# A change to a kernel

A Trainium2 kernel in Tile. Each change is traced through the code before it is run; then its result is given, and at the end why.

## The inputs

From the reference program:

~~~python
D_MODEL = 1024
BATCH = 1
SEQ = 512
DEPTH = 2
N_EVEN = (DEPTH + 1) // 2
N_ODD = DEPTH // 2
RMS_EPS = 1e-6
A_HEADS = 8
A_KV_HEADS = 2
A_HEAD_DIM = 64
A_WINDOW = 128
B_HEADS = 4
B_KEY_DIM = 64
B_VAL_DIM = 128
B_GATE_RANK = 16
B_GATE_TAU = 16.0
B_CHUNK = 64
C_HEADS = 8
C_HEAD_DIM = 128
C_BLOCK = 256
C_TOPK = 3
C_ROW_BLOCK = 128
REL_BUCKETS = 32
REL_MAX_DIST = 128
REL_HEADS = 8
MOE_GROUPS = 4
MOE_EXPERTS_PER_GROUP = 8
MOE_EXPERTS = MOE_GROUPS * MOE_EXPERTS_PER_GROUP
MOE_TOPK = 2
MOE_HIDDEN = 512
MOE_ROW_BLOCK = 128
EVEN_SPLITS = (A_HEADS * A_HEAD_DIM, A_KV_HEADS * A_HEAD_DIM, A_KV_HEADS * A_HEAD_DIM,
               B_HEADS * B_KEY_DIM, B_HEADS * B_KEY_DIM, B_HEADS * B_VAL_DIM,
               B_HEADS * B_VAL_DIM, B_GATE_RANK)
EVEN_IN = sum(EVEN_SPLITS)
EVEN_MIX = A_HEADS * A_HEAD_DIM + B_HEADS * B_VAL_DIM
ODD_MIX = C_HEADS * C_HEAD_DIM
kernel_name = 'hybrid_swa_gla_moba_hmoe_block'
_drawn_inputs = setup_inputs
def setup_inputs(seed: int = 0) -> dict:
    key = jax.random.key(seed)
    ks = iter(jax.random.split(key, 32))
    D = D_MODEL
    def nrm(shape, s):
        return jax.random.normal(next(ks), shape, jnp.float32) * s
    return {
        'x': nrm((BATCH, SEQ, D), 1.0),
        'c': nrm((BATCH, D), 1.0),
        'rel_bias': nrm((REL_BUCKETS, REL_HEADS), 0.5),
        'ada_w': nrm((DEPTH, D, 6 * D), 0.5 * D ** -0.5),
        'ada_b': nrm((DEPTH, 6 * D), 0.02),
        'norm1_w': 1.0 + nrm((DEPTH, D), 0.05),
        'norm2_w': 1.0 + nrm((DEPTH, D), 0.05),
        'even_w_in': nrm((N_EVEN, D, EVEN_IN), D ** -0.5),
        'even_w_out': nrm((N_EVEN, EVEN_MIX, D), EVEN_MIX ** -0.5),
        'a_q_norm': 1.0 + nrm((N_EVEN, A_HEAD_DIM), 0.05),
        'a_k_norm': 1.0 + nrm((N_EVEN, A_HEAD_DIM), 0.05),
        'a_sinks': nrm((N_EVEN, A_HEADS), 0.5),
        'b_gate_up': nrm((N_EVEN, B_GATE_RANK, B_HEADS * B_KEY_DIM), B_GATE_RANK ** -0.5),
        'b_gate_bias': nrm((N_EVEN, B_HEADS * B_KEY_DIM), 0.1),
        'b_out_norm': 1.0 + nrm((N_EVEN, B_VAL_DIM), 0.05),
        'odd_w_in': nrm((N_ODD, D, 3 * ODD_MIX), D ** -0.5),
        'odd_w_out': nrm((N_ODD, ODD_MIX, D), ODD_MIX ** -0.5),
        'c_q_norm': 1.0 + nrm((N_ODD, C_HEAD_DIM), 0.05),
        'c_k_norm': 1.0 + nrm((N_ODD, C_HEAD_DIM), 0.05),
        'moe_w_group': nrm((DEPTH, D, MOE_GROUPS), D ** -0.5),
        'moe_b_group': nrm((DEPTH, MOE_GROUPS), 0.01),
        'moe_w_expert': nrm((DEPTH, D, MOE_EXPERTS), D ** -0.5),
        'moe_b_expert': nrm((DEPTH, MOE_EXPERTS), 0.01),
        'moe_w1': nrm((DEPTH, MOE_EXPERTS, D, MOE_HIDDEN), D ** -0.5),
        'moe_w3': nrm((DEPTH, MOE_EXPERTS, D, MOE_HIDDEN), D ** -0.5),
        'moe_w2': nrm((DEPTH, MOE_EXPERTS, MOE_HIDDEN, D), MOE_HIDDEN ** -0.5),
    }
def setup_inputs(seed=0):
    import zlib
    import numpy as np
    out = dict(_drawn_inputs(seed))
    spreads = {}
    factors = {'a_q_norm': 8.0,
     'a_k_norm': 7.074,
     'a_sinks': 46.208,
     'b_gate_bias': 4.244,
     'b_out_norm': 4.119,
     'c_q_norm': 8.0,
     'c_k_norm': 8.0,
     'moe_b_group': 8.0,
     'moe_b_expert': 7.882}
    for name, (base, spread) in spreads.items():
        noise = np.random.default_rng([zlib.crc32(name.encode()), seed]).standard_normal(out[name].shape)
        drawn = base * np.exp(spread * noise) if base else spread * noise
        out[name] = jnp.asarray(drawn.astype(out[name].dtype))
    for name, factor in factors.items():
        out[name] = (out[name] * factor).astype(out[name].dtype)
    return out
~~~

## The kernel

This version passes the check below. Parts that the changes do not touch are left out, as marked.

~~~python
from contextlib import ExitStack
from collections import deque
from itertools import chain, cycle
import concourse.bass as bass
import concourse.tile as tile
from concourse import mybir
from concourse._compat import with_exitstack
F32 = mybir.dt.float32
F32R = mybir.dt.float32r
BF16 = mybir.dt.bfloat16
I32 = mybir.dt.int32
AF = mybir.ActivationFunctionType
OP = mybir.AluOpType
# ... lines 14 to 16 left out
P = 128
D = 1024
T = 512
KT = D // P
NT = T // P
E = 32
WIN = 64
# ... lines 24 to 26 left out
class Ring:
# ... lines 28 to 33 left out
    def add(self, tiles, kind):
        for t in tiles:
            self.free.append((t, kind))
        self.pump()
# ... lines 38 to 52 left out
    def get(self, key):
        self.pump()
        return self.loaded[key][0]
# ... lines 56 to 59 left out
def tile_hybrid_block(ctx, tc, a, out):
    nc = tc.nc
    V, S, G, PE, SP = nc.vector, nc.scalar, nc.gpsimd, nc.tensor, nc.sync
    def pool(stack, name, bufs=1, side="left", space=None):
# ... lines 64 to 76 left out
    toknum = cst.tile([P, NT, 2], F32R, name="toknum")
# ... lines 78 to 102 left out
    g2r = cst.tile([P, 512], F32, name="g2r")
# ... lines 104 to 132 left out
    NK = 6
# ... lines 134 to 177 left out
        S.activation(y, t, AF.Exp, scale=-0.5)
# ... lines 179 to 181 left out
        V.scalar_tensor_tensor(r, t, 1.5, y, op0=OP.add, op1=OP.mult)
# ... lines 183 to 211 left out
    def ada_finish(tmp, ps):
        while ada_end:
            lm, j = ada_end.popleft()
            acc, brow = acc_of[lm, j]
            if j in (2, 5):
                p = None
                for h in range(2):
                    hs = slice(512 * h, 512 * h + 512)
# ... lines 220 to 242 left out
    def ada_step(tmp, ps, n=1):
        for _ in range(n):
# ... lines 245 to 271 left out
    for l in range(2):
        s1, s2 = "left", "right"
        tiles = ((0, 1, 2, 3), (3, 2, 1, 0))[l]
        with ExitStack() as att:
# ... lines 276 to 282 left out
            g1_of.append(com.tile([P, D], F32, name="g1"))
# ... lines 284 to 289 left out
            def tiles_first(first, high, low):
# ... lines 291 to 294 left out
                for i in range(NT * first):
                    low(i, slice(128 * i, 128 * i + 128))
            def proj_tok(key, n_ada):
                banks = [ppP.tile([P, 512], F32, name="pp") for _ in range(NT)]
                for k in range(KT):
                    hi, lo = split_w(ring.get((key, k // 4)).rearrange("p (k c) -> p k c", k=4)[:, k % 4, :],
                                     V if key == ("o", 0, 0) and k < 2 else G)
                    tiles_first(k < KT - 1, lambda i, ts: (
                        PE.matmul(banks[i], hTh[:, k, ts], hi, start=(k == 0), stop=False),
                        PE.matmul(banks[i], hTl[:, k, ts], hi, start=False, stop=False)),
                        lambda i, ts: PE.matmul(banks[i], hTh[:, k, ts], lo, start=False, stop=(k == KT - 1)))
# ... lines 306 to 308 left out
                return banks
            def proj_T(get, m, n_ada):
                bank = ppP.tile([P, 512], F32, name="pp")
                for q in range(2):
                    hi = com.tile([P, 4, 128], F32R, name="whi", bufs=2)
                    lo = com.tile([P, 4, 128], F32R, name="wlo", bufs=2)
                    src = get(q)
                    S.copy(hi[:, :, 0:m], src)
                    G.tensor_tensor(lo[:, :, 0:m], src, hi[:, :, 0:m].bitcast(F32), OP.subtract)
                    for kk in range(4):
                        k = 4 * q + kk
                        PE.matmul(bank[0:m], hi[:, kk, 0:m], hTh[:, k, :], start=(k == 0), stop=False)
                        PE.matmul(bank[0:m], hi[:, kk, 0:m], hTl[:, k, :], start=False, stop=False)
                        PE.matmul(bank[0:m], lo[:, kk, 0:m], hTh[:, k, :], start=False, stop=(k == KT - 1))
                    ada_step(com, ppA, n_ada)
                return bank
            def head_norm(src, nh, hd, dst):
                sq = com.tile([P, 512], F32, name="sq", bufs=2)
                S.activation(sq[:, 0:nh * hd], src, AF.Square)
# ... lines 328 to 330 left out
                V.tensor_tensor(dst, src.rearrange("p (h d) -> p h d", h=nh),
                                r.unsqueeze(2).broadcast_to([P, nh, hd]), OP.mult)
            def fetch_raw(bank):
                raw = com.tile([P, 512], F32, name="raw", bufs=2)
                S.copy(raw, bank)
                return raw
            if l == 0:
                per = pool(att, "per0", side=s1)
                oAh = per.tile([P, 4, T], F32R, name="oAh")
                oAl = per.tile([P, 4, T], F32R, name="oAl")
                vb = per.tile([P, NT, 512], F32, name="vb")
                kbT = per.tile([P, 2, T], F32, name="kbT")
                qbT = per.tile([P, 2, T], F32, name="qbT")
# ... lines 344 to 346 left out
            else:
                qkp = pool(att, "qk1", side=s2)
                per = pool(att, "per1", side=s1)
                qg1 = qkp.tile([P, 4, T], F32, name="qg1")
                kg1 = qkp.tile([P, 4, T], F32, name="kg1")
                oA = [per.tile([P, 4, T], F32R, name=f"o{n}") for n in ("Ah", "Al")]
                strip1 = per.tile([P, 4, 256], F32, name="strip1")
            with ExitStack() as ln:
                tmp = pool(ln, f"lnt{l}", side=s1)
                if l == 0:
                    rowsb = tmp.tile([45, P], F32, name="rowsb")
                    SP.dma_start(rowsb, a["ROWS"])
                    SP.dma_start(cf, a["CF"][:, 0:552])
                    condb = tmp.tile([P, KT, 32], F32, name="condb")
                    quart = tmp.tile([P, 1], F32, name="quart")
                    S.dma_start(quart, a["CF"][:, 552:553])
                    adabr = tmp.tile([96, P], F32, name="adabr")
# ... lines 364 to 369 left out
                    ring.add([tmp.tile([P, 2048], F32, name=f"wT{i}") for i in range(2)], "T")
                    ring.add(slots_a, "A")
                    relb = tmp.tile([33, 8], F32, name="relb")
                    V.memset(relb, 1.0)
                    G.dma_start(relb[0:32, :], a["rel_bias"])
                    G.dma_start(wab, a["WAB"])
# ... lines 376 to 380 left out
                    S.activation(e8, cols[:, 0:8], AF.Exp, scale=-1.0)
# ... lines 382 to 391 left out
                xn = tmp.tile([P, NT, D], F32, name="xn")
# ... lines 393 to 398 left out
                with tc.high_priority():
                    r = rsqrt(sm, ss, NT, 1.0 / D, "ln")
                    for h in range(2):
                        hs = slice(512 * h, 512 * h + 512)
                        for i in range(NT):
                            if i % 2:
                                S.activation(xn[:, i, hs], x_t[:, i, hs], AF.Identity, scale=r[:, i:i + 1])
                            else:
                                V.tensor_scalar(xn[:, i, hs], x_t[:, i, hs], r[:, i:i + 1], None, op0=OP.mult)
                sc, sh = mcol[l][0], mcol[l][1]
                for k in range(KT):
                    if l == 0 and k % 2 == 0:
                        ada_cols(tmp, ppA, condb, quart, 1, k // 2)
                        ada_cols(tmp, ppA, condb, quart, 0, k // 2)
                    p = transpose_to(ppA, [xn[:, i, 128 * k:128 * k + 128] for i in range(NT)])
                    t = tmp.tile([P, T], F32, name="ht", bufs=2)
                    S.activation(hTh[:, k, :], p, AF.Identity, scale=sc[:, k:k + 1], bias=sh[:, k:k + 1])
                    if l == 0:
                        S.activation(t, p, AF.Identity, scale=sc[:, k:k + 1], bias=sh[:, k:k + 1])
                    else:
                        V.tensor_scalar(t, p, sc[:, k:k + 1], sh[:, k:k + 1], op0=OP.mult, op1=OP.add)
                    (G if k % 2 or l == 0 else V).tensor_tensor(hTl[:, k, :], t, hTh[:, k, :].bitcast(F32), OP.subtract)
                if l == 0:
                    for h in range(2):
                        hs = slice(384 * h, 384 * h + 384)
                        cb = com.tile([33, 512], F32, name="raw", bufs=2)
                        G.dma_start(cb[:, 0:384], a["CB"][:, hs])
                        p = ppA.tile([P, 512], F32, name="pa")
                        PE.matmul(p[0:8, 0:384], relb, cb[:, 0:384], start=True, stop=True)
                        vrow = com.tile([8, 512], F32, name="sq", bufs=2)
                        V.tensor_copy(vrow[:, 0:384], p[0:8, 0:384])
                        S.dma_start(vbias[:, hs], vrow[:, 0:384])
                    V.tensor_copy(trib, below)
                    V.tensor_copy(toknum, cf[:, 544:552].rearrange("p (t c) -> p t c", c=2))
            if l == 0:
                load_router(0)
                ring.drop("C")
                ring.drop("T")
# ... lines 437 to 439 left out
            def add_out(banks, i, c2, eng):
                cs = slice(512 * c2, 512 * c2 + 512)
                yt = com.tile([P, 512], F32, name="sq", bufs=2)
                V.tensor_tensor(yt, banks, g1_of[l][:, cs], OP.mult)
                eng.tensor_tensor(x_t[:, i, cs], x_t[:, i, cs], yt, OP.add)
            def out_a(c2, oh, ol):
                banks = [ppP.tile([P, 512], F32, name="pp") for _ in range(NT)]
                for k in range(4):
                    w = ring.get(("wo", l, k // 2)).rearrange("p (k c) -> p k c", k=2)[:, k % 2, :]
                    hi, lo = split_w(w[:, 512 * c2:512 * c2 + 512])
                    tiles_first(k < 3, lambda i, ts: (
                        PE.matmul(banks[i], oh[:, k, ts], hi, start=(k == 0), stop=False),
                        PE.matmul(banks[i], ol[:, k, ts], hi, start=False, stop=False)),
                        lambda i, ts: PE.matmul(banks[i], oh[:, k, ts], lo, start=False, stop=(k == 3)))
                    if c2 == 1 and k % 2 == 1:
                        ring.done(("wo", l, k // 2))
                for i in range(NT):
                    add_out(banks[i], i, c2, G)
            whf, wlf = (t_.rearrange("p k t -> p (k t)") for t_ in (hTh, hTl))
            def split_wout():
                for k in range(4):
                    w = ring.get(("wo", l, 2 + k // 2)).rearrange("p (k c) -> p k c", k=2)[:, k % 2, :]
                    hi, lo = whf[:, 1024 * k:1024 * k + 1024], wlf[:, 1024 * k:1024 * k + 1024]
                    S.copy(hi, w)
                    G.tensor_tensor(lo, w, hi.bitcast(F32), OP.subtract)
                    if k % 2 == 1:
                        ring.done(("wo", l, 2 + k // 2))
            def out_b(i, oh, ol):
                ts = slice(128 * i, 128 * i + 128)
                banks = [ppP.tile([P, 512], F32, name="pp") for _ in range(2)]
                for c2 in range(2):
                    for k in range(4):
                        cs = slice(1024 * k + 512 * c2, 1024 * k + 512 * c2 + 512)
                        for o_, wf, st_, sp_ in ((oh, whf, k == 0, False), (oh, wlf, False, False),
                                                 (ol, whf, False, k == 3)):
                            PE.matmul(banks[c2], o_[:, k, ts], wf[:, cs], start=st_, stop=sp_)
                    add_out(banks[c2], i, c2, V)
            sc2, sh2 = mcol[l][2], mcol[l][3]
            def fold_router():
                t = com.tile([P, KT, 36], F32, name="sq", bufs=2)
# ... lines 480 to 486 left out
            def norm2(tmp, i):
                ss = sm.tile([P, 1], F32, name="ss2")
                S.activation(tmp.tile([P, D], F32, name="xn2"), x_t[:, i, :], AF.Square, accum_out=ss)
                rsqrt(sm, ss, 1, 1.0 / D, "l2", out=r2[:, i:i + 1])
                xT = []
                for q in range(2):
                    t = com.tile([P, 4, 128], F32, name=("raw", ("stg", "pt")[l])[q], bufs=2 + l * q)
                    p = transpose_to(ppA, [x_t[:, i, 512 * q + 128 * k:512 * q + 128 * k + 128] for k in range(4)])
                    (V.tensor_copy, S.copy)[q](t, p.rearrange("p (k t) -> p k t", k=4))
                    xT.append(t)
                p = ppA.tile([P, 512], F32, name="pa")
                for k in range(KT):
                    PE.matmul(p[:, 0:36], xT[k // 4][:, k % 4, :], wr[:, k, :], start=(k == 0), stop=(k == KT - 1))
                V.scalar_tensor_tensor(lgt[:, i, :], p[:, 0:36], r2[:, i:i + 1], br, op0=OP.mult, op1=OP.add)
                t = com.tile([P, D], F32, name="adaacc")
                S.activation(t, x_t[:, i, :], AF.Identity, scale=r2[:, i:i + 1])
                G.dma_start(h2d[l][128 * i:128 * i + 128, :], t)
            def flip_strip(dst, kind, h0, hk):
# ... lines 505 to 507 left out
                V.tensor_tensor(dst, hk[:, :, ::-1], hk[:, :, ::-1], OP.max)
            if l == 0:
                sq_ = ExitStack()
                per2 = pool(sq_, "swq", side=s1)
                qT = per2.tile([P, 4, T], F32, name="qT")
                kT = per2.tile([P, T], F32, name="kT")
                va = per2.tile([P, NT, 128], F32, name="va")
                banks = proj_tok("kvq", 0)
                for i in range(NT):
                    ts = slice(128 * i, 128 * i + 128)
                    raw = fetch_raw(banks[i])
                    G.tensor_copy(va[:, i, :], raw[:, 128:256])
# ... lines 520 to 523 left out
                wkb = ring.get(("kb", 0)).rearrange("p (k c) -> p k c", k=8)
# ... lines 525 to 528 left out
                with ExitStack() as g1s:
# ... lines 530 to 533 left out
                    abT = gp.tile([17, T], F32, name="abT")
                    V.memset(abT, 1.0)
                    la = gp.tile([P, NT, 256], F32, name="la")
                    eb = [gp.tile([P, T], F32, name=f"eb{q}") for q in range(2)]
# ... lines 538 to 540 left out
                    for i in range(NT):
                        p = ppA.tile([P, 512], F32, name="pa")
                        PE.matmul(p[:, 0:256], abT[:, 128 * i:128 * i + 128], guprow, start=True, stop=True)
                        az = com.tile([P, 512], F32, name="sq", bufs=2)[:, 0:256]
                        S.activation(az, p[:, 0:256], AF.Abs)
                        S.activation(az, az, AF.Exp, scale=-1.0)
                        S.activation(az, az, AF.Ln, bias=1.0, scale=1.0)
                        V.scalar_tensor_tensor(la[:, i, :], p[:, 0:256], 0.0, az, op0=OP.min, op1=OP.subtract)
                    for pr in range(2):
                        p = ppA.tile([P, 512], F32, name="pa")
                        for i in range(NT):
                            PE.matmul(p[:, 128 * i:128 * i + 128], la[:, i, 128 * pr:128 * pr + 128], umat,
                                      start=True, stop=True)
                        S.activation(eb[0], p, AF.Exp, scale=1.0 / 16)
                        S.activation(eb[1], p, AF.Exp, scale=-1.0 / 16)
                        V.tensor_copy(dec[:, pr, :], eb[0].rearrange("p (c t) -> p c t", c=8)[:, :, 63])
                        V.scalar_tensor_tensor(qbT[:, pr, :], qbT[:, pr, :], 64 ** -0.5, eb[0], op0=OP.mult, op1=OP.mult)
                        V.tensor_tensor(kbT[:, pr, :], kbT[:, pr, :], eb[1], OP.mult)
                        V.tensor_tensor(kdT, kbT[:, pr, :].rearrange("p (c t) -> p c t", c=8),
                                        dec[:, pr, :].unsqueeze(2).broadcast_to([P, 8, 64]), OP.mult)
                        p = transpose_to(ppA, [kdT[:, 2 * i:2 * i + 2, :].rearrange("p c t -> p (c t)") for i in range(NT)])
                        S.copy(kd[:, :, 128 * pr:128 * pr + 128], p.rearrange("p (i d) -> p i d", i=NT))
                banks = proj_tok("qa", 1)
                for i in range(NT):
                    raw = fetch_raw(banks[i])
                    stg = com.tile([P, 4, 2, 64], F32, name="stg", bufs=2)
# ... lines 567 to 570 left out
                with ExitStack() as sw:
                    swp = pool(sw, "swa", side=s1)
                    strip = swp.tile([P, 8, 256], F32, name="strip")
                    for h0 in range(0, 8, 2):
                        hk = swp.tile([P, 2, 2, 256], F32, name="lg", bufs=3)
                        flip_strip(strip[:, h0:h0 + 2, :], 0, h0, hk[:, 0])
                    sink2 = sinkb.rearrange("p (v a b) -> p a v b", v=2, a=2)
                    def swa_a(g2, n):
                        k0 = 0 if n == 0 else 128
                        nk = 128 + k0
                        pk = [ppA.tile([P, 512], F32, name="pa") for _ in range(2)]
                        lg = swp.tile([P, 2, 2, 256], F32, name="lg", bufs=3)
# ... lines 583 to 598 left out
                        for kv in range(2):
                            for gg in range(2):
                                c4 = 2 * kv + gg
                                S.activation(lg[:, kv, gg, 0:nk], lg[:, kv, gg, 0:nk], AF.Exp,
                                             bias=m4[:, c4:c4 + 1], scale=1.0, accum_out=den[:, c4:c4 + 1])
# ... lines 604 to 614 left out
                    def swa_b(g2, n, lg):
                        nb = 1 if n == 0 else 2
                        pt = swp.tile([P, 2, 2, 256], F32, name="pt", bufs=2)
# ... lines 618 to 629 left out
                        src = po[:, 0:256].rearrange("p (g q) -> p g q", g=2)
                        S.copy(hi, src)
                        V.tensor_tensor(oAl[:, 2 * g2:2 * g2 + 2, 128 * n:128 * n + 128], src, hi.bitcast(F32),
                                        OP.subtract)
                    last = None
                    for n in range(NT):
                        for g2 in range(2):
                            lg = swa_a(g2, n)
                            if last is not None:
# ... lines 639 to 645 left out
                srb = gp.tile([P, 4, T], F32, name="srb")
                st = gp.tile([P, 8, 2, 128], F32, name="state")
                banks = proj_tok("vb", 1)
                for i in range(NT):
                    S.copy(vb[:, i, :], banks[i])
                V.memset(st[:, 0], 0.0)
                for c in range(7):
                    i, r0 = c // 2, 64 * (c % 2)
                    p = ppA.tile([P, 512], F32, name="pa")
                    for pr in range(2):
                        for hh in range(2):
                            PE.matmul(p[64 * hh:64 * hh + 64, 128 * pr:128 * pr + 128],
                                      kd[r0:r0 + 64, i, 128 * pr + 64 * hh:128 * pr + 64 * hh + 64],
                                      vb[r0:r0 + 64, i, 256 * pr + 128 * hh:256 * pr + 128 * hh + 128],
                                      start=True, stop=True, skip_group_check=True)
                    for pr in range(2):
                        V.scalar_tensor_tensor(st[:, c + 1, pr, :], st[:, c, pr, :], dec[:, pr, c:c + 1],
                                               p[:, 128 * pr:128 * pr + 128], op0=OP.mult, op1=OP.add)
                for hh in range(4):
                    def get(q, hh=hh):
                        return ring.get(("rb", q)).rearrange("p (k c) -> p k c", k=4)[:, :, 128 * hh:128 * hh + 128]
                    b = proj_T(get, 128, 0)
                    s1t = com.tile([P, 512], F32, name="sq", bufs=2)
                    S.activation(s1t, b, AF.Exp, scale=-1.0)
                    S.activation(s1t, s1t, AF.Ln, bias=1.0, scale=1.0)
                    S.activation(s1t, s1t, AF.Exp, scale=-1.0)
# ... lines 672 to 674 left out
                op_ = pool(glo, "oTB", side=s2)
                oBh = op_.tile([P, 4, T], F32R, name="oBh")
                oBl = op_.tile([P, 4, T], F32R, name="oBl")
                at_of, stg_of = {}, {}
                def gla_a(i):
                    ts = slice(128 * i, 128 * i + 128)
                    at = at_of[i] = gp.tile([P, 4, 128], F32, name="at", bufs=2)
                    pa2 = [ppA.tile([P, 512], F32, name="pa") for _ in range(2)]
                    for hh in range(4):
                        pr, od = hh // 2, hh % 2
                        PE.matmul(pa2[od][:, 128 * pr:128 * pr + 128], kbT[64 * od:64 * od + 64, pr, ts],
                                  qbT[64 * od:64 * od + 64, pr, ts], start=True, stop=True)
# ... lines 687 to 689 left out
                def gla_b(i):
                    at = at_of.pop(i)
                    stg = stg_of[i] = com.tile([P, 4, 128], F32, name="stg", bufs=2)
                    for od in range(2):
                        po = ppA.tile([P, 512], F32, name="pa")
                        for pr in range(2):
                            hh, hs = 2 * pr + od, slice(128 * pr, 128 * pr + 128)
                            PE.matmul(po[:, hs], at[:, hh, :], vb[:, i, 128 * hh:128 * hh + 128],
                                      start=True, stop=False, skip_group_check=True)
                            for r in range(2):
# ... lines 700 to 702 left out
                                PE.matmul(po[64 * r:64 * r + 64, hs],
                                          qbT[64 * od:64 * od + 64, pr, 64 * c:64 * c + 64],
                                          st[64 * od:64 * od + 64, c, pr, :], start=False, stop=True,
                                          skip_group_check=True)
                        head_norm(po[:, 0:256], 2, 128, stg[:, od::2, :])
                def gla_c(i):
                    ts = slice(128 * i, 128 * i + 128)
                    stg = stg_of.pop(i)
                    p = transpose_to(ppA, [stg[:, hh] for hh in range(4)])
                    ob = com.tile([P, 4, 128], F32, name="sq", bufs=2)
                    V.tensor_tensor(ob, p.rearrange("p (h t) -> p h t", h=4), srb[:, :, ts], OP.mult)
                    S.copy(oBh[:, :, ts], ob)
                    V.tensor_tensor(oBl[:, :, ts], ob, oBh[:, :, ts].bitcast(F32), OP.subtract)
# ... lines 716 to 746 left out
            else:
# ... lines 748 to 750 left out
                qg = [g0p.tile([P, 4, T], F32, name="qg0"), qg1]
                kg = [g0p.tile([P, 4, T], F32, name="kg0"), kg1]
                strips = [g0p.tile([P, 4, 256], F32, name="strip0"), strip1]
                oT = [oA]
                def prep_strip(g):
                    for h0 in range(0, 4, 2):
                        hk = com.tile([P, 512], F32, name="lg", bufs=3)
                        flip_strip(strips[g][:, h0:h0 + 2, :], 1, 4 * g + h0,
                                   hk.rearrange("p (h c) -> p h c", h=2))
                def qk_proj(j, g):
                    banks = proj_tok(("o", j, g), 0 if j == g == 0 else 1)
                    for i in range(NT):
                        raw = fetch_raw(banks[i])
# ... lines 764 to 766 left out
                        ts = slice(128 * i, 128 * i + 128)
# ... lines 768 to 771 left out
                def v_proj(g):
                    banks = proj_tok(("o", 2, g), 1)
                    for i in range(NT):
                        S.copy(vts[g][:, i, :], banks[i])
                def unit_a(g, i, hh):
# ... lines 777 to 779 left out
                    lg = com.tile([P, 512], F32, name="lg", bufs=3)
# ... lines 781 to 790 left out
                    S.activation(lg[:, 0:nk], lg[:, 0:nk], AF.Exp, bias=m1, scale=1.0, accum_out=dn)
# ... lines 792 to 794 left out
                def unit_b(g, i, hh, lg):
                    nk = 128 * (i + 1)
                    pt = com.tile([P, 512], F32, name="pt", bufs=3)
# ... lines 798 to 803 left out
                    ts = slice(128 * i, 128 * i + 128)
                    oh, ol = oT[g]
                    S.copy(oh[:, hh, ts], po[:, 0:128])
                    V.tensor_tensor(ol[:, hh, ts], po[:, 0:128], oh[:, hh, ts].bitcast(F32), OP.subtract)
                def units(g, i):
                    last = None
                    for hh in range(4):
                        lg = unit_a(g, i, hh)
                        if last is not None:
# ... lines 813 to 830 left out
                vts.append(g1p.tile([P, NT, 512], F32, name="vt1"))
                oB = [g1p.tile([P, 4, T], F32R, name=f"o{n}") for n in ("Bh", "Bl")]
                oT.append(oB)
# ... lines 834 to 844 left out
                norm2(l2t, 3)
                out_b(2, *oB)
                units(1, 0)
                norm2(l2t, 2)
                out_b(1, *oB)
                out_b(0, *oB)
                norm2(l2t, 1)
                norm2(l2t, 0)
                l2s.close()
        aring.drop("C")
        moe = ctx.enter_context(ExitStack())
        wB = pool(moe, f"wB{l}", side=s1)
        ring.add([wB.tile([P, 2048], F32, name=f"wB{l}_{i}") for i in range(NB)], "B")
        ring.add(slots_c, "C")
        mk_ = pool(moe, f"mk{l}", side=s1)
# ... lines 860 to 866 stand in the diff
        pick = mk_.tile([1, 2], I32, name="pick")
        with ExitStack() as rt:
            rp = pool(rt, f"rt{l}", side=s1)
            ps = pool(rt, f"rtp{l}", bufs=2, space=PSUM)
            def rtile(shape, name, dt=F32):
                return rp.tile([P] + shape, dt, name=name)
            def bc(ap, n):
                return ap.unsqueeze(2).broadcast_to([P, NT, n])
            pw = ps.tile([P, 512], F32, name="busy", bufs=1)
            for _ in range(3):
                tc.keep_in_program_order(PE.matmul(pw, ones, cf[:, 0:512], start=True, stop=True))
            def first_max(src, m, w, f, g):
                t, n = src.shape[1], src.shape[2]
                m, w, f = m[:, g], w[:, g, :], f[:, g]
                wide = [P, t, n]
                V.tensor_reduce(m, src, axis=AX.X, op=OP.max)
                V.tensor_tensor(w, src, m.unsqueeze(2).broadcast_to(wide), OP.is_equal)
# ... lines 884 to 891 left out
            for g in ((slice(0, 3), slice(3, 4)), (slice(1, 4), slice(0, 1)))[l]:
                nt = g.stop - g.start
                if nt == 1:
                    i = g.start
                    c = slice(i, i + 1)
                    def first_one(src, m, w, f, n):
                        V.scalar_tensor_tensor(w, src, m, down32[:, 0:n], op0=OP.is_equal, op1=OP.mult)
# ... lines 899 to 935 left out
            tc.keep_in_program_order(V.tensor_tensor(ge, gl_, bc(gm, 4), OP.subtract))
# ... lines 937 to 940 left out
            ex = rtile([NT], "ex")
            tc.keep_in_program_order(V.tensor_tensor(ex, v2, v1, OP.subtract))
            S.activation(ex, ex, AF.Exp)
            g_1 = rtile([NT], "g_1")
            V.tensor_scalar(g_1, ex, 1.0, None, op0=OP.add)
            V.reciprocal(g_1, g_1)
            V.tensor_tensor(g_1, g_1, pg, OP.mult)
            g_2 = rtile([NT], "g_2")
            V.tensor_tensor(g_2, g_1, ex, OP.mult)
            S.activation(fst, g_2, AF.Silu)
            V.tensor_tensor(mk1, mk1, bc(g_1, E), OP.mult)
            V.tensor_tensor(mk2, mk2, bc(g_2, E), OP.mult)
            V.tensor_tensor(gd, mk1[:, :, ::-1], mk2[:, :, ::-1], OP.add)
        ps = pool(moe, f"mps{l}", bufs=1, space=PSUM)
# ... lines 955 to 961 stand in the diff
                            rdx.unsqueeze(3).broadcast_to([P, NT, ne, WIN]), OP.is_equal)
# ... lines 963 to 980 stand in the diff
            else:
                V.tensor_scalar(dst, src, sc2[:, kk:kk + 1], sh2[:, kk:kk + 1], op0=OP.mult, op1=OP.add)
        def flip_rows(xT, q, src):
            p = bank("tr")
            for k in range(4):
                PE.transpose(p[:, 128 * k:128 * k + 128], src[:, 512 * q + 128 * k:512 * q + 128 * k + 128], ident)
            for k in range(4):
                modulate(xT[:, 4 * q + k, :], p[:, 128 * k:128 * k + 128], 4 * q + k, S)
        def flip_rows_fast(xT, q, src):
            ps_ = [bank("cmb") for _ in range(2)]
            for k in range(4):
# ... lines 992 to 1008 stand in the diff
                PE.matmul(p[64 * h:64 * h + 64, :], xT[:, k, off:off + 64], w[:, k % 2, :, 256 * h:256 * h + 256],
                          start=(k == 0), stop=(k == KT - 1), skip_group_check=True)
        def flip_hidden(gt, psn, eng=S.copy):
            p = bank(psn)
            for c2 in range(2):
                PE.transpose(p[:, 128 * c2:128 * c2 + 128], gt[:, 128 * c2:128 * c2 + 128], ident)
# ... lines 1015 to 1023 stand in the diff
                for h in range(2):
                    PE.matmul(py[64 * h:64 * h + 64, :], gT[:, kt % 2, 64 * (kt // 2):64 * (kt // 2) + 64],
# ... lines 1026 to 1051 stand in the diff
            for w in range(7):
                V.tensor_scalar(code[:, w, :], cnt, float(WIN * (w + 1)), None, op0=OP.is_gt)
                V.scalar_tensor_tensor(code[:, w, :], down32, float(32 * (6 - w)), code[:, w, :], op0=OP.add, op1=OP.mult)
                if w % 2:
                    yield
            V.tensor_scalar(w7, code.rearrange("p w e -> p (w e)"), 0.0, None, op0=OP.is_gt)
            V.tensor_reduce(n_win, w7, axis=AX.X, op=OP.add)
            yield
        def last_expert():
            m, d, has, t1, t2 = (mu.tile([P, 1], F32, name=n) for n in ("wm", "wd", "wh", "wt", "ws"))
            oh, pm = (mu.tile([P, E], F32, name=n) for n in ("woh", "wpm"))
            cf_ = code.rearrange("p w e -> p (w e)")
            V.tensor_copy(w7, cf_)
            w73 = w7.rearrange("p (w e) -> p w e", w=7)
            V.memset(w73[:, :, 0:NK], 0.0)
# ... lines 1067 to 1071 left out
            V.tensor_tensor(cf_, cf_, w7, OP.subtract)
# ... lines 1073 to 1076 left out
            V.tensor_tensor(pm, pm, oh, OP.subtract)
            V.tensor_reduce(t1, pm, axis=AX.X, op=OP.add)
            yield
            V.tensor_tensor(pm, pm, down32, OP.subtract)
# ... lines 1081 to 1087 left out
            for src, dst in ((rd, rd2), (gd, gd2)):
                V.tensor_tensor(t4, src[:, :, E - 1:E].broadcast_to([P, NT, E]), src, OP.subtract)
# ... lines 1090 to 1092 left out
                V.tensor_tensor(dst[:, :, 0:E], src, t4, OP.add)
                V.tensor_tensor(dst[:, :, E - 1], src[:, :, E - 1], su, OP.subtract)
                V.scalar_tensor_tensor(dst[:, :, E], src[:, :, E - 1], has, su, op0=OP.mult, op1=OP.subtract)
                yield
            V.tensor_tensor(t2, m, d, OP.subtract)
            V.tensor_scalar(t2, t2, 2.0, -7.0 * WIN, op0=OP.mult, op1=OP.add)
            V.tensor_scalar(rd2[:, :, E], rd2[:, :, E], t2, None, op0=OP.add)
            V.tensor_tensor(n_win, n_win, has, OP.subtract)
# ... lines 1101 to 1103 left out
        def next_window(rdw, gw):
            m, d = (mu.tile([P, 1], F32, name=n) for n in ("wm", "wd"))
            oh = mu.tile([P, E], F32, name="woh")
# ... lines 1107 to 1114 left out
            for src, dst in ((gd, gw), (rd, rdw)):
                V.tensor_tensor(t4, src, ob, OP.mult)
                V.tensor_reduce(dst, t4, axis=AX.X, op=OP.add)
            V.tensor_tensor(t4[:, 0, :], oh, down32, OP.mult)
            V.tensor_reduce(d, t4[:, 0, :], axis=AX.X, op=OP.add)
            V.tensor_tensor(m, m, d, OP.subtract)
            V.tensor_scalar(m, m, 2.0, -7.0 * WIN, op0=OP.mult, op1=OP.add)
            V.tensor_scalar(rdw, rdw, m, None, op0=OP.add)
            V.tensor_scalar(d, d, -1.0, 32.0, op0=OP.mult, op1=OP.add)
            V.tensor_scalar(d, d, 31.0, None, op0=OP.min)
            V.tensor_copy(pick[:, 0:1], d[0:1, :])
        def window():
            rdw, gw = (mu.tile([P, NT], F32, name=n) for n in ("rdw", "gw"))
            next_window(rdw, gw)
            ev = nc.values_load(pick[0:1, 0:1], engines=(mybir.EngineType.SP,), min_val=0, max_val=E - 1)
# ... lines 1130 to 1138 stand in the diff
                PE.transpose(p[:, 64 * k:64 * k + 64], xgo[0:64, 128 * k:128 * k + 128], ident[0:64, 0:64])
            for k in range(KT):
                modulate(xTo[:, k, 0:64], p[:, 64 * k:64 * k + 64], k, S)
# ... lines 1142 to 1216 stand in the diff
                with tc.For_i(1, nv):
# ... lines 1218 to 1227 stand in the diff
        moe.close()
def _consts():
    import math
    import numpy as np
    f = np.float32
    i = np.arange(128)
    cfm = np.zeros((128, 553), f)
    cfm[:, 0:128] = np.eye(128)
    cfm[:, 128:256] = (i[:, None] <= i[None, :]) & (i[:, None] // 64 == i[None, :] // 64)
    cfm[:, 256:384] = i % 64
    cfm[:, 384:416] = 32 - np.arange(32)
    cfm[:, 416:544] = i[:, None] < i[None, :]
    for t in range(4):
        cfm[:, 544 + 2 * t] = i
        cfm[:, 545 + 2 * t] = 128 * t - 4096
# ... lines 1243 to 1269 left out
def _win_slots():
    return [(key, i) for key, (_, _, n) in _win_cols().items() for i in range(KT * n // 2048)]
def _slots(w, n):
    import numpy as np
    r, c = w.shape
    return np.ascontiguousarray(w.reshape(r // (P * n), n, P, c).transpose(0, 2, 1, 3)).reshape(-1, P, n * c)
def _weights(inputs):
# ... lines 1277 to 1291 left out
    return {"WIN": win, "ADAC": adac, "WOUT": wout, "W13": w13.reshape(2, E, 4, P, 2048),
# ... lines 1293 to 1295 left out
def kernel(**inputs):
# ... lines 1297 to 1305 left out
    for name, v in host.items():
        arrays[f"in_{name}"] = v
        aps[name] = nc.dram_tensor(f"in_{name}", v.shape, mybir.dt.from_np(v.dtype), kind="ExternalInput").ap()
    o = nc.dram_tensor("out_0", (1, T, D), F32, kind="ExternalOutput").ap()
# ... lines 1310 to 1313 left out
~~~

## The check

Each version is built for the chip and then run in the instruction-level simulator with its race detector on. The run must end, and the outputs must be finite and agree with the reference within bounds. A version can fail by a data race, a semaphore race, a deadlock, NaN or inf, wrong values, a read of memory that it has not written, or a refusal by the build. The simulator fills memory that was never written with NaN and refuses most reads of bytes that still belong to an earlier tile. Tile gives a tile its slot at its first write; tiles of one tag take their slots in the order in which the code first writes them, while other ready work may be reordered; a deadlock over slots is found when the kernel is built. The race detector takes semaphore waits and drains, with what follows from them, as order. Queue order serves between TensorE's matmuls and transposes, except in the row-tile case below; on another engine it does not order a compute instruction's write after an earlier compute instruction's read, whatever the distance. It also counts as data races, when nothing orders them, two engines on one PSUM bank and 32-partition quadrant, reads included; two matmuls from different row tiles of one tiling mode into one bank and quadrant; and two Pool instructions in which different Q7 cores both read or both write the same 16 partitions, the cores being counted from each operand's start partition. A wait on an engine's compute instruction covers its earlier compute instructions. Most reads of SBUF or PSUM bytes last written under another tensor's name are refused, padding included.

## Change 1, to the kernel above

~~~diff
--- before.py
+++ after.py
@@ -860,7 +860,7 @@
         rd = mk_.tile([P, NT, E], F32, name="rd")
         gd = mk_.tile([P, NT, E], F32, name="gd")
         rd2 = mk_.tile([P, NT, E + 2], F32, name="rd2")
-        gd2 = mk_.tile([P, NT, E + 1], F32, name="gd2")
+        gd2 = mk_.tile([P, NT, E + 2], F32, name="gd2")
         perm_of[l] = mk_.tile([1, E], I32, name="perm")
         cnt = mk_.tile([P, E], F32, name="cnt")
         code = wr.rearrange("p k e -> p (k e)")[:, 0:7 * E].rearrange("p (w e) -> p w e", w=7)
@@ -955,7 +955,7 @@
         mt = pool(moe, f"mt{l}", side=s2)
         mu = pool(moe, f"mu{l}", side=s2)
         def select(rdx, m):
-            sel = mt.tile([P, NT, 128], F32R, name="sel")[:, :, 0:m]
+            sel = mt.tile([P, NT, 128], F32R, name="sel", bufs=2)[:, :, 0:m]
             ne = m // WIN
             V.tensor_tensor(sel.rearrange("p i (e s) -> p i e s", e=ne),
                             slotrow[:, 0:m].rearrange("p (e s) -> p e s", e=ne).unsqueeze(1).broadcast_to([P, NT, ne, WIN]),
@@ -963,18 +963,33 @@
             return sel
         def bank(name):
             return ps.tile([P, 512], F32, name=name, bufs=4 if name == "cmb" else 1)
-        def gather(sel, m):
+        rg_two = [mt.tile([P, NT, 6], F32R, name=f"rg{n}") for n in range(2)]
+        def gates_of(pr):
+            rg = rg_two[pr % 2]
+            g = (gd if 2 * pr < NK else gd2)[:, :, 2 * pr:2 * pr + 2]
+            V.tensor_copy(rg[:, :, 2:6:2], g)
+            V.tensor_tensor(rg[:, :, 3:6:2], g, rg[:, :, 2:6:2].bitcast(F32), OP.subtract)
+            return rg
+        def slot_sums(p, sel, m, rhs):
+            for i in range(NT):
+                PE.matmul(p[0:m, 0:rhs.shape[2]], sel[:, i, :], rhs[:, i, :], start=(i == 0), stop=(i == NT - 1))
+        def slot_gates(p):
+            gs = mu.tile([P, 2], F32, name="gs", bufs=3)
+            for o in range(2):
+                src = slice(64 * o, 64 * o + 64)
+                for h in range(2):
+                    V.tensor_scalar(gs[64 * h:64 * h + 64, o:o + 1], p[src, 2 * o:2 * o + 1], p[src, 2 * o + 1:2 * o + 2], None,
+                                    op0=OP.add)
+            return gs
+        def gather(sel, m, rhs, xg):
             p = bank("num")
-            for i in range(NT):
-                PE.matmul(p[0:m, 0:2], sel[:, i, :], toknum[:, i, :], start=(i == 0), stop=(i == NT - 1))
+            slot_sums(p, sel, m, rhs)
             num = mu.tile([P, 1], I32, name="num", bufs=2)
             V.tensor_scalar(num[0:m], p[0:m, 0:1], p[0:m, 1:2], 4096.0, op0=OP.add, op1=OP.add)
-            xg = next(xg_of)
             G.indirect_dma_start(xg[0:m], None, h2d[l][:], bass.IndirectOffsetOnAxis(ap=num[0:m, 0:1], axis=0),
                                  bounds_check=T - 1, oob_is_err=False)
-            return xg
+            return p
         xg_two = [mt.tile([P, D], F32, name=f"xg{n}") for n in range(2)]
-        xg_of = cycle(xg_two)
         def modulate(dst, src, kk, eng):
             if eng is S:
                 S.activation(dst, src, AF.Identity, scale=sc2[:, kk:kk + 1], bias=sh2[:, kk:kk + 1])
@@ -992,17 +1007,17 @@
                 PE.transpose(ps_[k % 2][:, 128 * k:128 * k + 128], src[:, 512 * q + 128 * k:512 * q + 128 * k + 128], ident)
             for k in range(4):
                 modulate(xT[:, 4 * q + k, :], ps_[k % 2][:, 128 * k:128 * k + 128], 4 * q + k, (V, S)[k % 2])
-        def flip_sel(sel, m, psn, tag=""):
+        def flip_sel(sel, psn, dst):
             p = bank(psn)
+            m = sel.shape[2]
             for i in range(NT):
                 PE.transpose(p[0:m, 128 * i:128 * i + 128], sel[:, i, :].bitcast(F32), ident)
-            s2s = []
-            for ee in range(m // WIN):
-                t = (mu if tag else mt).tile([P, T], F32R, name=f"s2{tag}", bufs=1 if tag else 4)
+            for ee, t in enumerate(dst):
                 S.copy(t[0:64], p[64 * ee:64 * ee + 64])
-                V.tensor_copy(t[64:128], p[64 * ee:64 * ee + 64])
-                s2s.append(t)
-            return s2s
+            def twice():
+                for t in dst:
+                    V.tensor_copy(t[64:128], t[0:64])
+            return twice
         def stage1_k(wt, p, xT, off, k):
             w = wt(k // 2).rearrange("p (k m c) -> p k m c", k=2, m=2)
             for h in range(2):
@@ -1015,9 +1030,8 @@
             gT = mu.tile([P, 2, 128], F32, name="gT")
             eng(gT, p[:, 0:256].rearrange("p (c s) -> p c s", c=2))
             return gT
-        def new_y2():
-            return [mu.tile([P, 512], F32R, name="y2", bufs=2) for _ in range(2)]
-        def stage2(wt, gT, low=(G, V), y2=None, between=None):
+        y2_free = deque(mt.tile([P, 512], F32R, name=f"y2_{n}") for n in range(4))
+        def stage2(wt, gT, low, y2, gate=None):
             py = bank("py")
             for kt in range(4):
                 w = wt(4 + kt // 2).rearrange("p (k c) -> p k c", k=2)
@@ -1026,26 +1040,28 @@
                               w[:, kt % 2, 512 * h:512 * h + 512], start=(kt == 0), stop=(kt == 3),
                               skip_group_check=True)
             yt = mu.tile([P, 512], F32, name="ytm")
-            V.tensor_tensor(yt, py, g2r, OP.mult)
-            if between is not None:
-                between()
-            y2 = new_y2() if y2 is None else y2
+            if gate is None:
+                V.tensor_tensor(yt, py, g2r, OP.mult)
+            else:
+                V.scalar_tensor_tensor(yt, py, gate, g2r, op0=OP.mult, op1=OP.mult)
             for h in range(2):
                 hs, ls = slice(64 * h, 64 * h + 64), slice(64 - 64 * h, 128 - 64 * h)
                 S.copy(y2[h][hs], yt[hs])
                 low[h].tensor_tensor(y2[h][ls], yt[hs], y2[h][hs].bitcast(F32), OP.subtract)
-            return y2
-        def combine(gate, s2, y2, j, tmp=None):
-            i, h = j // 2, j % 2
-            p = bank("cmb")
-            PE.matmul(p, s2[:, 128 * i:128 * i + 128], y2[h], start=True, stop=True)
+        def bring_back(parts, i, h, psn="cmb"):
+            p = bank(psn)
+            for n, (s2, y2) in enumerate(parts):
+                PE.matmul(p, s2[:, 128 * i:128 * i + 128], y2[h], start=(n == 0), stop=(n == len(parts) - 1))
             xs = x_t[:, i, 512 * h:512 * h + 512]
-            if tmp is None:
-                V.scalar_tensor_tensor(xs, p, gate(i), xs, op0=OP.mult, op1=OP.add)
-            else:
-                t = next(xg_of)[:, 0:512] if tmp == "xg" else mu.tile([P, 512], F32, name=tmp)
-                S.activation(t, p, AF.Identity, scale=gate(i))
-                G.tensor_tensor(xs, xs, t, OP.add)
+            def add(gate=None, tmp=None):
+                if tmp is not None:
+                    S.activation(tmp, p, AF.Identity, scale=1.0 if gate is None else gate)
+                    G.tensor_tensor(xs, xs, tmp, OP.add)
+                elif gate is None:
+                    V.tensor_tensor(xs, p, xs, OP.add)
+                else:
+                    V.scalar_tensor_tensor(xs, p, gate, xs, op0=OP.mult, op1=OP.add)
+            return add
         def new_xT():
             return mt.tile([P, KT, 128], F32, name="xT", bufs=2)
         def find_windows():
@@ -1130,9 +1146,10 @@
             for i in range(6):
                 load_w(spare[i], l, ev, i)
             wt = lambda i: spare[i]
-            y2o = [mt.tile([P, T], F32R, name="s2", bufs=4) for _ in range(2)]
+            y2o = list(y2_free)[0:2]
             sel = select(rdw.unsqueeze(2), WIN)
-            xgo = gather(sel, WIN)
+            xgo = xg_two[0]
+            gather(sel, WIN, rg_two[0][:, :, 0:2], xgo)
             xTo = new_xT()
             p = bank("tr")
             for k in range(KT):
@@ -1142,75 +1159,98 @@
             p = bank("h13")
             for k in range(KT):
                 stage1_k(wt, p, xTo, 0, k)
-            gt = mu.tile([P, 256], F32, name="gt")
+            gt = mu.tile([P, 512], F32, name="ytm")[:, 0:256]
             S.activation(gt, p[:, 0:256], AF.Silu)
             V.tensor_tensor(gt, gt, p[:, 256:512], OP.mult)
-            s2o = flip_sel(sel, WIN, "cmb", "o")[0]
-            stage2(wt, flip_hidden(gt, "tr"), low=(V, V), y2=y2o)
-            for j in (0, 2, 4, 6, 1, 3, 5, 7):
-                combine(lambda i: gw[:, i:i + 1], s2o, y2o, j, tmp={4: "xg", 3: "ytm"}.get(j))
+            s2o = mt.tile([P, T], F32R, name="s2", bufs=2)
+            flip_sel(sel, "cmb", [s2o])()
+            stage2(wt, flip_hidden(gt, "tr"), (V, V), y2o)
+            for j in range(8):
+                i = j % 4
+                bring_back([(s2o, y2o)], i, j // 4)(gw[:, i:i + 1], xgo[:, 0:512] if j in (2, 5) else None)
         def sel_of(pr):
             return select((rd if 2 * pr < NK else rd2)[:, :, 2 * pr:2 * pr + 2], 128)
         with tc.manual_schedule():
-            sel = sel_of(0)
             xT = new_xT()
+            for t in rg_two:
+                V.tensor_copy(t[:, :, 0:2], toknum)
             for t in xg_two:
                 V.memset(t, 0.0)
-            xgs = {0: gather(sel, 128)}
-            s2s = {0: flip_sel(sel, 128, "tr")}
-            sel = sel_of(1)
-            xgs[1] = gather(sel, 128)
+            sels = [sel_of(0)]
+            gather(sels[0], 128, rg_two[0][:, :, 0:2], xg_two[0])
+            sels.append(sel_of(1))
+            gather(sels[1], 128, rg_two[1][:, :, 0:2], xg_two[1])
             pw = bank("py")
             for _ in range(4):
                 PE.matmul(pw, ones, cf[:, 0:512], start=True, stop=True)
             for h in range(2):
-                flip_rows_fast(xT, h, xgs[0])
+                flip_rows_fast(xT, h, xg_two[0])
             xTs = {0: xT}
             w7 = mk_.tile([P, 7 * E], F32, name="w7")
             n_win = mk_.tile([P, 1], F32, name="n_win")
             V.memset(rd2[:, :, E + 1], -BIG)
+            V.memset(gd2[:, :, E + 1], 0.0)
             search = chain(find_windows(), last_expert())
-            pend = None
             NP = E // 2 + 1
+            gs, s2s, y2s = {}, {}, {}
             for e in range(E + 1):
                 pr, odd = e // 2, e % 2
                 wt = lambda i, e=min(e, E - 1): ring.get(("w", l, e, i))
                 ahead = pr + 2
-                if odd and ahead < NP:
-                    sel = sel_of(ahead)
+                if odd:
+                    if ahead < NP:
+                        sel = sel_of(ahead)
+                        rg = gates_of(ahead)
+                    self_ = sel_of(pr)
                 p13 = bank("h13")
                 for k in range(KT):
                     stage1_k(wt, p13, xTs[pr], 64 * odd, k)
                 for i in range(4 * (e != E - 1)):
                     ring.done(("w", l, min(e, E - 1), i))
-                gt = mu.tile([P, 256], F32, name="gt")
+                gt = mu.tile([P, 512], F32, name="ytm")[:, 0:256]
                 S.activation(gt, p13[:, 0:256], AF.Silu)
                 if pr + 1 < NP:
                     if not odd:
                         xTs[pr + 1] = new_xT()
-                    flip_rows(xTs[pr + 1], odd, xgs[pr + 1])
+                    flip_rows(xTs[pr + 1], odd, xg_two[(pr + 1) % 2])
+                more = []
                 if odd and ahead < NP:
-                    xgs[ahead] = gather(sel, 128)
+                    p = gather(sel, 128, rg, xg_two[ahead % 2])
+                    more.append(lambda p=p: gs.__setitem__(ahead, slot_gates(p[:, 2:6])))
+                if e == 0:
+                    for n in range(2):
+                        p = bank("cmb")
+                        slot_sums(p, sels[n], 128, gates_of(n)[:, :, 2:6])
+                        gs[n] = slot_gates(p)
                 V.tensor_tensor(gt, gt, p13[:, 256:512], OP.mult)
-                for j in range(4 * (e > 0)):
-                    if j == 2:
-                        gT = flip_hidden(gt, "num", V.tensor_copy)
-                    combine(*pend, j)
-                if e == 0:
-                    gT = flip_hidden(gt, "num", V.tensor_copy)
-                def between(e=e, pr=pr, odd=odd, pend=pend):
-                    for j in range(4, 8 * (e > 0)):
-                        combine(*pend, j)
-                    if not odd and pr + 1 < NP:
-                        s2s[pr + 1] = flip_sel(sel, 128, "tr")
-                y2 = stage2(wt, gT, (V, V) if e == E else (G, V), between=between)
+                parts = []
+                if e > 1:
+                    parts = [(s2s[pr - 1][o], y2s[2 * pr - 2 + o]) for o in range(2)]
+                    more += [bring_back(parts, i, odd) for i in range(2)]
+                gT = flip_hidden(gt, "num", V.tensor_copy)
+                if e > 1:
+                    more += [bring_back(parts, i, odd) for i in range(2, NT)]
+                for add in more:
+                    add()
+                if odd:
+                    s2s[pr] = [mt.tile([P, T], F32R, name="s2", bufs=2) for _ in range(2)]
+                    flip_sel(self_, "h13", s2s[pr])()
+                for _, y2 in parts:
+                    y2_free.append(y2[odd])
+                if e == E:
+                    s2s[pr] = [xg_two[1][:, 0:512].bitcast(F32R)]
+                    flip_sel(select(rd2[:, :, E:E + 1], WIN), "tr", s2s[pr])()
+                y2s[e] = [y2_free.popleft() for _ in range(2)]
+                stage2(wt, gT, (V, V) if e == E else (G, V), y2s[e], gs[pr][:, odd:odd + 1])
                 for i in range(4, 6 * (e != E - 1)):
                     ring.done(("w", l, min(e, E - 1), i))
-                pend = (lambda i, e=e: (gd if e < NK else gd2)[:, i, e:e + 1], s2s[pr][odd], y2)
                 for _ in range(5):
                     next(search, None)
                 if e == 2:
                     assert next(search, 0) == 0
+            for i in range(NT):
+                bring_back(parts, i, 1)()
+            y2_free.extend(y2[1] for _, y2 in parts)
             nv = nc.values_load(pick[0:1, 1:2], min_val=0, max_val=15)
             spare = [t for t, kind in ring.free if kind == "B"][:6]
             with tc.If(nv > 1):
@@ -1218,10 +1258,12 @@
                     window()
             if l == 0:
                 S.preload_act_table_set("natural_log_exp_and_others")
+            banks = ["cmb"] * 4 + ["py", "h13", "tr", "num"]
+            adds = [bring_back([(s2s[E // 2][0], y2s[E])], j % 4, j // 4, banks[j]) for j in range(8)]
             for j in range(8):
-                combine(*pend, j, tmp={2: "xg", 5: "ytm"}.get(j))
+                i, hs = j % 4, slice(512 * (j // 4), 512 * (j // 4) + 512)
+                adds[j](None, xg_two[0][:, 512 * (j == 5):512 * (j == 5) + 512] if j in (2, 5) else None)
                 if l == 1:
-                    i, hs = j // 2, slice(512 * (j % 2), 512 * (j % 2) + 512)
                     SP.dma_start(out[0, 128 * i:128 * i + 128, hs], x_t[:, i, hs])
         ring.drop("B")
         ring.drop("C")
~~~

### Trace

1. Hunks in order.
- `gd2` widens from E+1 to E+2 columns.
- `sel` gets `bufs=2`.
- `rg_two`, `gates_of`, `slot_sums` and `slot_gates` are new. `gather` takes `rhs` and `xg` and returns its PSUM tile `p` in bank tag "num".
- `flip_sel` writes given tiles and duplicates SBUF to SBUF.
- `new_y2` becomes the four fixed tiles of `y2_free`. `stage2` applies the gate.
- `combine` becomes `bring_back`, whose add is deferred and which sums two experts in one bank.
- `window()` uses `y2_free`, `xg_two[0]`, one "s2" and "ytm" for `gt`.
- The expert loop collects deferred reads in `more`. The tail uses all eight banks.

2. Gate columns. `rg[:, :, 2:6:2]` is columns 2 and 4 and `3:6:2` is 3 and 5, so p[:, 2:6] holds hi0, lo0, hi1, lo1. `slot_gates` reads rows 64o..64o+63 at columns 2o and 2o+1, and writes both halves of `gs[:, o]`. In `py`, rows 64h+s are slot s, column half h, so `gs[pr][:, odd:odd+1]` matches. The output is SBUF, with one PSUM tensor and a PSUM pointer scalar. The Trainium skill's VectorE PSUM limit is one tensor input, and pointer scalars do not count. Legal.

3. Last columns. For pr=16, `gates_of` reads gd2[:, :, 32:34], which needs 34 columns, and there are 34. Column 33 comes from `V.memset(gd2[:, :, E + 1], 0.0)`. Column 32 and the rest come from `last_expert`, exhausted at e=2 by the assertion. The first read of gd2 is at e=3 (ahead=3, 6 is not below NK). Written in time.

4. Are columns 0:2 of `rg` written before the first gather? `V.tensor_copy(t[:, :, 0:2], toknum)` precedes it. At e=0 only columns 2:6 are used, after `gates_of(n)`. No unwritten byte is read.

5. `sel`, two slots. sels[0] and sels[1] are last read at e=0. At e=1, sel_of(2) and sel_of(0) take the two slots. At e=3 both earlier ones have been read by the gather and `flip_sel` of e=1. At e=31 only `self_` is made. Each new first write follows the last read in code order.

6. y2 counts. e=0 pops 2, e=1 pops 2, leaving 0. e=2 builds parts from y2s[0] and y2s[1], issues the h=0 matmuls, appends both [0] tiles and pops them. e=3 does the same with [1]. At e=32 two are appended and two popped. After the loop, h=1 is brought back and two tiles return, so `list(y2_free)[0:2]` in `window` does not touch y2s[32]. The count holds.

7. "s2", two slots. At odd e the old pair s2s[pr-1] has its last matmuls before `flip_sel(self_, "h13", s2s[pr])` writes. s2s[15] is last read before the windows. s2s[16] is xg_two[1], last read by `flip_rows` at e=29, while the gather for 16 goes to xg_two[0]. No overlap.

8. "gs", three slots: gs[0] and gs[1] at e=0, gs[2] at e=1. gs[3] at e=3 takes the slot of gs[0], last read at e=1. Fine. "ytm" with one slot: `gt` ends at the transpose, `yt` is written afterwards, and the next `gt` waits for yt's reads. Also fine.

9. Bank "cmb", four slots: at e≥2 four `bring_back` tiles are open, and all adds run before the next iteration's. "h13": p13 is last read by `V.tensor_tensor(gt, gt, p13[:, 256:512], OP.mult)`, before `flip_sel` uses the bank. Closed.

10. Bank "num", one slot (`bufs=4 if name == "cmb" else 1`). Trip e=1: `p = gather(sel, 128, rg, xg_two[0])` fills num tile A. `more.append(lambda p=p: gs.__setitem__(ahead, slot_gates(p[:, 2:6])))` defers four VectorE reads of A. Next comes `gT = flip_hidden(gt, "num", V.tensor_copy)`: `p = bank(psn)` is num tile B, first written by PE.transpose, followed by a VectorE copy out of B. Only then does `for add in more: add()` run and read A.

11. Can B get its slot? It needs A released, and A is released after all its accessors, including the four `slot_gates` reads. In code order on VectorE these stand behind the copy out of B. That copy needs the transposes, and they need the slot. The cycle is transposes → release of A → slot_gates → VectorE copy of B → transposes.

12. Could the scheduler lift `slot_gates` over the copy? Outside a manual block, ready work may be reordered, and the reads need only the gather's matmuls. This code lies inside `with tc.manual_schedule():`, whose definition is not printed; its name says that written order holds. The old code took its y2 tiles only after `between()` had issued the older reads, which agrees with written order mattering.

13. Other trips. e=0 reads its "cmb" sums at once and is safe. Every odd e from 1 to 29 repeats the pattern, and at e=31 ahead=17 is not below NP=17. So e=1 is the first place.

14. Tail: eight `bring_back` tiles occupy cmb×4, py, h13, tr and num. All earlier tiles there have been read, and each add reads its own. Scratch xg_two[0] was filled or memset and is no longer needed. Fine.

15. Space per partition: y2 +8−4 KiB, s2 4→2 slots −4 KiB, "s2o" −2, gt −1, sel +2. This is about −1 KiB net plus small tiles, so no refusal for space.

16. Weighing: values, slots and legality hold everywhere but "num". There the old tile's reads are written behind an instruction that needs the new tile. In written order this is a slot cycle that the build finds, before any data could be wrong. Only a scheduler free to advance `slot_gates` within the manual block would escape. The forecast is a deadlock.

Verdict before the run: it deadlocks (chance of passing: 33 in 100).

### Result

The version deadlocked.

~~~text
DeadlockException: Deadlock detected!
Tile num_3031 (needed by I-3032, InstMatmult from kernel.py::1029) is waiting for a slot of tag 'num' (without tag= or offset=, a tile's tag is its name) of pool 'mps0' (bufs=1); all of that tag's slots are held by num_3020.
If the tiles on a line above must be live at the same time, raise bufs= for their tag or give some of them another tag.
  line 1352, in kernel: with tile.TileContext(nc) as tc:
~~~

## Trying a fix

Step 11 found it: num_3020 is the gather's bank at e=1, and num_3031, wanted by I-3032 at line 1029, is the one `flip_hidden` transposes into. The deferred `slot_gates` reads must be issued before that transpose, while tag 'num' keeps one slot.

~~~diff
--- before.py
+++ after.py
@@ -1217,5 +1217,5 @@
                 if odd and ahead < NP:
                     p = gather(sel, 128, rg, xg_two[ahead % 2])
-                    more.append(lambda p=p: gs.__setitem__(ahead, slot_gates(p[:, 2:6])))
+                    gs[ahead] = slot_gates(p[:, 2:6])
                 if e == 0:
                     for n in range(2):
~~~

All reads of the gather's bank now precede `flip_hidden`, so its one slot can be released. The "gs" tile is taken earlier, but gs[pr], gs[pr+1] and gs[pr+2] fill exactly three slots, and the slot reused was last read in the trip before. No space is added. The deferred "cmb" adds hold four tiles for four slots. The remaining risk is a second fault in later trips, the window block or the tail, which the early deadlock could have hidden. Chance of passing: 83 in 100.

The patched version passed the check.

The passing run confirms that no later trip, window or tail deadlocks behind the first fault; it was not run on a chip. The patch cures the fault and gives up only the deferral: `slot_gates` now precedes the `gt` product in VectorE's written order. The "cmb" adds stay deferred. The forecast's "last read in the trip before" is false: the reused "gs" slot was last read two trips earlier, at e=1 for e=3.

## Why change 1 failed

The message shows the first half of the deciding rule: a tile whose tag has one buffer cannot start until the earlier tile of that tag gives up the slot. The other half is Tile's: the release of a tile waits for all of its reads. Inside `tc.manual_schedule()` reads written after the next tile's first write did not free the slot. Before change 1, `gather` read its "num" tile entirely before it returned, so `flip_hidden` could share the tag.

On a chip. The build stops while the instructions are being ordered, so no program exists and nothing reaches a chip.

The trace in hindsight. Steps 10 and 11 decided it, and they hold.

Step 12 rested on a guess: `manual_schedule` is not printed, and its effect was taken from its name. The failing result settles that doubt, since `slot_gates` was not lifted over the transposes. Step 13's count holds: `ahead < NP` with NP=17 gives odd e from 1 to 29. Step 15's sum recounts to -1 KiB: +4, -4, -2, -1, +2.

The failing build never reached the simulator. The patched version keeps the y2, s2, sel and tail lines unchanged and passes, which agrees with steps 5, 6, 7 and 14 but tests none of them alone.

To carry over. When a change defers reads of a tile inside a manually ordered block, check that every new tile of its tag that is first written before those reads are issued still finds a free slot. With one buffer none does, so no new tile may come between when the deferred reads stand, in their engine's written order, behind an instruction that needs that new tile.
